# A change to a kernel

A Trainium2 kernel in Tile for eight cores. Each change is traced through the code before it is run; then its result is given, and at the end why.

## The inputs

From the reference program:

~~~python
D_MODEL = 1024
BATCH = 1
SEQ = 1024
DEPTH = 1
CHUNK = 64
HEAD_DIM = 64
A_HEADS = 4
A_LEFT_CHUNKS = 8
A_MAX_REL = 128
B_HEADS = 4
C_HEADS = 4
IDX_HEADS = 4
IDX_DIM = 64
TOPK_MAX = 256
N_BRANCH = 3
MIX_W = 256
D_FF = 2816
CONV_W = 3
Q_BLOCK = 128
ROPE_THETA = 10000.0
EPS = 1e-6
NEG = -1e30
COL_SIZES = (MIX_W, MIX_W, MIX_W,
             MIX_W, MIX_W, MIX_W, B_HEADS,
             MIX_W, HEAD_DIM, HEAD_DIM,
             IDX_HEADS * IDX_DIM, IDX_DIM, IDX_HEADS,
             N_BRANCH * D_MODEL)
N_IN = sum(COL_SIZES)
kernel_name = "hybrid_streaming_encoder"
_drawn_inputs = setup_float32
def setup_float32(seed: int = 0) -> dict:
    key = jax.random.key(0)
    ks = jax.random.split(key, 16)
    f32 = jnp.float32
    nrm = lambda k, shape, s: jax.random.normal(k, shape, f32) * s
    return {
        'x': nrm(ks[0], (BATCH, SEQ, D_MODEL), 1.0),
        'c': nrm(ks[1], (BATCH, D_MODEL), 1.0),
        'w_ada': nrm(ks[2], (DEPTH, D_MODEL, 6 * D_MODEL), D_MODEL ** -0.5),
        'b_ada': nrm(ks[3], (DEPTH, 6 * D_MODEL), 0.01),
        'norm_g': 1.0 + nrm(ks[4], (DEPTH, 4, D_MODEL), 0.05),
        'w_in': nrm(ks[5], (DEPTH, D_MODEL, N_IN), D_MODEL ** -0.5),
        'b_gate': nrm(ks[6], (DEPTH, N_BRANCH, D_MODEL), 0.01),
        'rel_table': nrm(ks[7], (DEPTH, A_HEADS, 2 * A_MAX_REL + 1), 0.2),
        'b_forget': jax.random.uniform(ks[8], (DEPTH, B_HEADS), f32, 1.0, 4.0),
        'w_branch': nrm(ks[9], (DEPTH, N_BRANCH, MIX_W, D_MODEL), MIX_W ** -0.5),
        'w_out': nrm(ks[10], (DEPTH, D_MODEL, D_MODEL), D_MODEL ** -0.5),
        'w_up': nrm(ks[11], (DEPTH, D_MODEL, 2 * D_FF), D_MODEL ** -0.5),
        'conv_w': nrm(ks[12], (DEPTH, CONV_W, D_FF), CONV_W ** -0.5),
        'conv_b': nrm(ks[13], (DEPTH, D_FF), 0.01),
        'w_down': nrm(ks[14], (DEPTH, D_FF, D_MODEL), D_FF ** -0.5),
    }
def setup_float32(seed=0):
    import zlib
    import numpy as np
    out = dict(_drawn_inputs(seed))
    spreads = {}
    factors = {'b_ada': 2.851, 'b_gate': 28.165, 'rel_table': 4.098, 'conv_b': 8.0}
    for name, (base, spread) in spreads.items():
        noise = np.random.default_rng([zlib.crc32(name.encode()), seed]).standard_normal(out[name].shape)
        drawn = base * np.exp(spread * noise) if base else spread * noise
        out[name] = __import__('jax').numpy.asarray(drawn.astype(out[name].dtype))
    for name, factor in factors.items():
        out[name] = (out[name] * factor).astype(out[name].dtype)
    return out
def setup_inputs():
    return {k: jnp.asarray(v).astype(jnp.bfloat16) for k, v in setup_float32(0).items()}
~~~

## The kernel

This version passes the check below. Parts that the changes do not touch are left out, as marked.

~~~python
import numpy as np
import ml_dtypes
from concourse import mybir
import concourse.bass as bass
BF = mybir.dt.bfloat16
F16 = mybir.dt.float16
F32 = mybir.dt.float32
AL = mybir.AluOpType
AF = mybir.ActivationFunctionType
AX = mybir.AxisListType
G8 = [list(range(8))]
NEG = -1e30
NIT = 13
def input_shard_spec():
    return {}
def _consts():
    bf = ml_dtypes.bfloat16
    ident = np.eye(128, dtype=np.float32)
    anti = ident[::-1].copy()
    cb = np.concatenate([ident, anti, np.ones((128, 128), np.float32)], 1).astype(bf)
    tri = np.triu(np.ones((128, 128), np.float32))
    pw = np.tile((2.0 ** -np.arange(0, 32)).astype(np.float32)[None], (128, 1))
# ... lines 23 to 42 left out
    ang = np.tile((pos[:, None] * inv[None]).T, (4, 1))
# ... lines 44 to 60 left out
def kernel(tc, ins, outs):
# ... lines 62 to 69 left out
    dscr = nc.dram_tensor("d_scr", [512], BF)
    pid = nc.sync.partition_id()
    isb = pid // 4
    colh = pid * 64 + isb * 512
    x_d = ins["x"][0]
    win = ins["w_in"][0].rearrange("(k p) n -> p k n", p=128)
    wad = ins["w_ada"][0].rearrange("(k p) n -> p k n", p=128)
    wup = ins["w_up"][0].rearrange("(k p) n -> p k n", p=128)
    wdn = ins["w_down"][0].rearrange("(k p) n -> p k n", p=128)
    wbr = ins["w_branch"][0].rearrange("b (k p) n -> p (b k) n", p=128)
    wou = ins["w_out"][0].rearrange("(k p) n -> p k n", p=128)
    def pool(fn, **kw):
        cm = fn(**kw)
        return cm, cm.__enter__()
    cP, P = pool(tc.sbuf_pool, name="per", bufs=1)
    cZ, ZP = pool(tc.sbuf_pool, name="zone", bufs=1)
    TAGS = {"mT": "a2k", "x1b": "a2k", "yo0": "ysb0", "yo1": "ysb1", "gT": "tg", "hm": "tz", "F": "tz2", "yc": "tz2"}
    def T(shape, dt, name):
        return P.tile(shape, dt, name=name, tag=TAGS.get(name, name))
    def Z(kb, shape, dt, name):
        return ZP.tile(shape, dt, name=name, tag=name, offset=int(kb * 1024))
    cPS, PS = pool(tc.psum_pool, name="psb", bufs=2)
    cPB, PB = pool(tc.psum_pool, name="pss", bufs=4)
    def big(dt=F32, n=1024):
        return PS.tile([128, n], dt, name="big")
    def sml(dt=F32, n=512):
        return PB.tile([128, n], dt, name="sml")
    mm = nc.tensor.matmul
    V = nc.vector
    S = nc.scalar
    g = nc.gpsimd
    SYNC = mybir.DependencyInfo(mybir.DependencyClass.Sync, mybir.DependencyReason.DATA)
    issued = []
    hold = []
    def ld(out, src, nbytes, win_=1 << 20):
        d = nc.sync.dma_start(out=out, in_=src)
        acc = 0
        for i_, b_ in reversed(issued):
            acc += b_
            if acc >= win_:
                tc.add_manual_dep(d.ins, i_.name, SYNC, reason="pace")
                break
        if hold:
            tc.add_manual_dep(d.ins, hold.pop().ins.name, SYNC, reason="pace")
        issued.append((d.ins, nbytes))
        return d
    cMS = tc.manual_schedule()
    cMS.__enter__()
    MB = 1 << 20
# ... lines 119 to 123 left out
    ld(cb[:], cb_d[:, :], 98304)
    ident = cb[:, 0:128]
    anti = cb[:, 128:256]
    onesb = cb[:, 256:384]
    wa1 = Z(32, [128, 8, 256], BF, "wa1")
    ld(wa1[:], wad[:, :, bass.ds(pid * 256, 256)], MB // 2)
    xo = T([128, 1024], BF, "xo")
    ld(xo[:], x_d[bass.ds(pid * 128, 128), :], MB // 4)
    relr = T([1, 257], BF, "relr")
    ld(relr[:], ins["rel_table"][0][bass.ds(pid % 4, 1), :], 514)
    cso = Z(141, [128, 384], F16, "cso")
    wC = Z(44, [128, 8, 712], BF, "wC")
    ld(cso[:], cso_d[bass.ds(pid, 1), :, :].rearrange("a p f -> (a p) f"), 98304, 700000)
    for k in range(0, 4, 2):
        ld(wC[:, k:k + 2, :], win[:, k:k + 2, 1536:2248], 364544, 1500000)
    qcT = T([128, 4, 128], BF, "qcT")
    qiT = T([64, 4, 128], BF, "qiT")
    kvo = T([128, 256], BF, "kvo")
    kvall = Z(88, [128, 8, 256], BF, "kvall")
    kcT = kvall[64:128, :, 0:128]
    kiT = kvall[0:64, :, 0:128]
    lfo = T([128, 8], BF, "lfo")
    lfall = T([128, 8, 8], BF, "lfall")
    lq = T([128, 8], F32, "lq")
    fb32 = T([128, 4], F32, "fb32")
    zk = Z(8, [128, 128], F16, "zk")
    tk1 = Z(9, [128, 128], F16, "tk1")
    tk2 = Z(10, [128, 128], F16, "tk2")
    wi = T([128, 4], F32, "wi")
    zq = Z(4, [128, 512], F16, "zq")
    dw = T([128, 4, 128], BF, "dw")
    tq1 = Z(5, [128, 512], F16, "tq1")
    tq2 = Z(6, [128, 512], F16, "tq2")
    qTa = Z(60, [128, 1024], BF, "qTa")
    kTa = Z(62, [128, 1024], BF, "kTa")
    vh = T([128, 8, 65], BF, "vh")
    drow = T([1, 256], BF, "drow")
    d32 = T([1, 2], F32, "d32")
    drz = T([1, 256], BF, "drz")
    F = T([128, 256], BF, "F")
    V.memset(drz[:], 0.0)
    V.memset(kvo[:, 192:256], 1.0)
    g.memset(qTa[64:96, :], 0.0)
    g.memset(qTa[96:128, :], 1.0)
    g.memset(kTa[64:128, :], 0.0)
# ... lines 169 to 173 left out
    S.activation(out=dum[:, 0:1], in_=mhalf[:, 0:1], func=AF.Tanh)
    P1T = T([128, 88], F32, "P1T")
    p = sml(BF, 1024)
    nc.tensor.transpose(p[:, 0:88], P1[:], ident[0:88, 0:88])
    V.tensor_copy(out=P1T[:], in_=p[:, 0:88])
    ngT, cT, baT = P1T[:, 0:32], P1T[:, 32:40], P1T[:, 40:88]
    cth = T([128, 8], F32, "cth")
    S.activation(out=cth[:], in_=cT, func=AF.Tanh, scale=0.5)
    cact = T([128, 8], BF, "cact")
    ch = T([128, 8], F32, "ch")
    V.tensor_scalar(out=ch[:], in0=cT, scalar1=0.5, scalar2=None, op0=AL.mult)
    V.scalar_tensor_tensor(out=cact[:], in0=cth[:], scalar=1.0, in1=ch[:], op0=AL.add, op1=AL.mult)
    m1 = T([128, 2], F32, "m1")
    p = sml()
    for i in range(7):
        mm(p[:, 0:384], lhsT=ident, rhs=cb[:], start=i == 0, stop=i == 6)
    p = sml()
    for f in range(2):
        for k in range(8):
            mm(p[:, f:f + 1], lhsT=wa1[:, k, f * 128:f * 128 + 128], rhs=cact[:, k:k + 1], start=k == 0, stop=k == 7)
    V.tensor_copy(out=m1[:], in_=p[:, 0:2])
    p = sml()
    for i in range(14):
        mm(p[:, 0:256], lhsT=wa1[:, i % 8, 0:128], rhs=wa1[:, i % 8, :], start=i == 0, stop=i == 13)
    def gather(dst, srcap, pat="R p f -> S p R f", kind="repeat"):
        with tc.collective(replica_groups=G8, shared_outs=[dst], sems=1) as cc:
            (rv,) = cc.sems
            n = cc.remote_dma_broadcast_einops(dst, srcap, remote_sem=rv, **{kind: pat})
            cc.wait_inc(rv, n, acquire=[dst])
    def rstd(out, src, n):
        V.tensor_scalar(out=out, in0=src, scalar1=1.0 / 1024, scalar2=1e-6, op0=AL.mult, op1=AL.add)
        g.tensor_tensor(out=out, in0=out, in1=mhalf[:, 0:n], op=AL.pow)
# ... lines 206 to 210 left out
    xn = Z(0, [128, 1024], BF, "xn")
    with tc.collective(replica_groups=G8, shared_outs=[M1[:]], sems=1) as cc:
        n_ = cc.remote_dma_broadcast_einops(M1[:], m1[:], remote_sem=cc.sems[0], repeat="R p f -> S p R f")
        hold.append(S.activation(out=jq[:], in_=xo[:], func=AF.Square, accum_out=s0[:, 0:1]))
        for k in range(4, 8, 2):
            ld(wC[:, k:k + 2, :], win[:, k:k + 2, 1536:2248], 364544, 1500000)
        rotm = cso[:, 256:384]
        bfo = T([128, 4], BF, "bfo")
        ld(bfo[:], ins["b_forget"][0:1, :].to_broadcast([128, 4]), 1024)
        bg3 = T([3, 128], BF, "bg3")
        ld(bg3[:], ins["b_gate"][0].flatten()[bass.ds(pid * 384, 384)].rearrange("(a f) -> a f", a=3), 768)
        P2 = T([88, 128], BF, "P2")
        fl = T([128, 16], F32, "fl")
        ld(fl[:], fl_d[bass.ds(pid, 1), :, :].rearrange("a p f -> (a p) f"), 8192)
        rstd(s0[:, 1:2], s0[:, 0:1], 1)
        V.tensor_scalar(out=xn[:], in0=xo[:], scalar1=s0[:, 1:2], scalar2=None, op0=AL.mult)
        cc.wait_inc(cc.sems[0], n_, acquire=[M1[:]])
    M1f = M1[:].rearrange("p r f -> p (r f)")
    V.tensor_tensor(out=b1[:], in0=M1f[:, 0:8], in1=baT[:, 0:8], op=AL.add)
    V.tensor_tensor(out=a1[:], in0=M1f[:, 8:16], in1=baT[:, 8:16], op=AL.add)
    V.scalar_tensor_tensor(out=a1[:], in0=a1[:], scalar=1.0, in1=ngT[:, 0:8], op0=AL.add, op1=AL.mult)
    hTo = T([128, 8, 128], BF, "hTo")
    hTh = [Z(16, [128, 8, 512], BF, "hTh0"), Z(24, [128, 8, 512], BF, "hTh1")]
    for q4 in range(4):
        p = sml(BF, 1024)
        for e in range(2):
            k = q4 * 2 + e
            nc.tensor.transpose(p[:, e * 128:e * 128 + 128], xn[:, k * 128:k * 128 + 128], ident)
        for e in range(2):
            k = q4 * 2 + e
            if q4 % 2 == 0:
                S.activation(out=hTo[:, k, :], in_=p[:, e * 128:e * 128 + 128], func=AF.Identity, scale=a1[:, k:k + 1], bias=b1[:, k:k + 1])
            else:
                V.tensor_scalar(out=hTo[:, k, :], in0=p[:, e * 128:e * 128 + 128], scalar1=a1[:, k:k + 1], scalar2=b1[:, k:k + 1], op0=AL.mult, op1=AL.add)
    def qrope(w):
        ws_ = slice(w * 256, w * 256 + 256)
        V.tensor_tensor(out=v2(tq1[:, ws_]), in0=v2(zq[:, ws_]), in1=b2_(cso[:, 0:128]), op=AL.mult)
        p = sml()
        mm(p[:, 0:256], lhsT=rotm, rhs=zq[:, ws_], start=True, stop=True)
        V.tensor_tensor(out=v2(tq2[:, ws_]), in0=v2(p[:, 0:256]), in1=b2_(cso[:, 128:256]), op=AL.mult)
        dst = (qiT, qcT)[w]
        for hf in range(2):
            dv = dst[w * 64:w * 64 + 64].rearrange("p (g e) s -> p g e s", e=2)[:, :, hf, :]
            sl = slice(hf * 64, hf * 64 + 64)
            V.tensor_tensor(out=dv, in0=v2(tq1[sl, ws_]), in1=v2(tq2[sl, ws_]), op=AL.add)
    b2_ = lambda a: a.rearrange("p (g s) -> p g s", g=1).to_broadcast([128, 2, 128])
    v2 = lambda a: a.rearrange("p (g s) -> p g s", g=2)
    with tc.collective(replica_groups=G8, shared_outs=[hTh[0][:], hTh[1][:], kvall[:], lfall[:]], sems=4) as cc:
        def hsend(hf):
            return cc.remote_dma_broadcast_einops(hTh[hf][:], hTo[:, hf * 4:hf * 4 + 4, :].rearrange("p k s -> p (k s)"), remote_sem=cc.sems[hf], repeat="R p f -> S p R f")
        ns = [hsend(0)]
        p = sml()
        pk_ = p[:, 0:128]
        p2_ = sml()
        for k in range(8):
            mm(pk_[0:64, :], lhsT=wC[:, k, 644:708], rhs=hTo[:, k, :], start=k == 0, stop=k == 7, tile_position=(0, 0))
        for k in range(8):
            mm(pk_[64:128, :], lhsT=wC[:, k, 260:324], rhs=hTo[:, k, :], start=k == 0, stop=k == 7, tile_position=(0, 64))
        for k in range(8):
            mm(p2_[:, 0:64], lhsT=hTo[:, k, :], rhs=wC[:, k, 324:388], start=k == 0, stop=k == 7)
        for c0 in (0, 708):
            o_ = 64 if c0 == 0 else 68
            for k in range(8):
                mm(p2_[:, o_:o_ + 4], lhsT=hTo[:, k, :], rhs=wC[:, k, c0:c0 + 4], start=k == 0, stop=k == 7)
        S.activation(out=zk[:], in_=pk_, func=AF.Copy)
        p = sml()
        mm(p[:, 0:128], lhsT=rotm, rhs=zk[:], start=True, stop=True)
        V.tensor_tensor(out=tk1[:], in0=zk[:], in1=cso[:, 0:128], op=AL.mult)
        S.activation(out=kvo[:, 128:192], in_=p2_[:, 0:64], func=AF.Copy)
        S.activation(out=wi[:], in_=p2_[:, 68:72], func=AF.Copy, scale=1.0 / 32)
        V.tensor_tensor(out=tk2[:], in0=p[:, 0:128], in1=cso[:, 128:256], op=AL.mult)
        kadd = V.tensor_tensor(out=kvo[:, 0:128], in0=tk1[:], in1=tk2[:], op=AL.add)
        nkv = cc.remote_dma_broadcast_einops(kvall[:], kvo[:], remote_sem=cc.sems[2], repeat="R p f -> S p R f")
        ns.append(hsend(1))
        V.tensor_copy(out=d32[:, 0:1], in_=relr[:, 256:257])
        V.tensor_scalar(out=drow[:, 0:256], in0=relr[:, 1:257], scalar1=d32[:, 0:1], scalar2=None, op0=AL.subtract)
        def qproj(w):
            p = sml()
            for gi, c0 in (((0, 388), (1, 516)) if w == 0 else ((0, 4), (1, 132))):
                for k in range(8):
                    mm(p[:, gi * 128:gi * 128 + 128], lhsT=wC[:, k, c0:c0 + 128], rhs=hTo[:, k, :], start=k == 0, stop=k == 7)
            S.activation(out=zq[:, w * 256:w * 256 + 256], in_=p[:, 0:256], func=AF.Copy, scale=1.0 if w == 0 else 0.125)
        qproj(0)
        qrope(0)
        V.tensor_tensor(out=fb32[:], in0=p2_[:, 64:68], in1=bfo[:], op=AL.add)
        S.activation(out=lq[:, 0:4], in_=fb32[:], func=AF.Abs)
        S.activation(out=lq[:, 0:4], in_=lq[:, 0:4], func=AF.Exp, scale=-1.0)
        S.activation(out=lq[:, 0:4], in_=lq[:, 0:4], func=AF.Ln, bias=1.0)
        V.scalar_tensor_tensor(out=lq[:, 4:8], in0=fb32[:], scalar=0.0, in1=lq[:, 0:4], op0=AL.min, op1=AL.subtract)
        V.tensor_copy(out=lfo[:, 0:4], in_=lq[:, 4:8])
        V.tensor_tensor(out=lfo[:, 4:8], in0=lq[:, 4:8], in1=lfo[:, 0:4], op=AL.subtract)
        for h in range(4):
            V.tensor_scalar(out=dw[:, h, :], in0=ident, scalar1=wi[:, h:h + 1], scalar2=None, op0=AL.mult)
        qproj(1)
        qrope(1)
        p = sml()
        for i in range(8):
            mm(p[:], lhsT=hTo[:, i % 8, :], rhs=wC[:, i % 8, 4:516], start=i == 0, stop=i == 7)
        cc.wait_inc(cc.sems[2], nkv, acquire=[kvall[:]])
        nlf = cc.remote_dma_broadcast_einops(lfall[:], lfo[:], remote_sem=cc.sems[3], repeat="R p f -> S p R f")
        for hf in range(2):
            cc.wait_inc(cc.sems[hf], ns[hf], acquire=[hTh[hf][:]])
        cc.wait_inc(cc.sems[3], nlf, acquire=[lfall[:]])
    hold.append(kadd)
    adm = T([128, 1024], BF, "adm")
    ld(adm[:], adm_d[bass.ds(pid, 1), :, :].rearrange("a p f -> (a p) f"), MB // 4)
    wqk = Z(142, [128, 8, 128], BF, "wqk")
    ld(wqk[:, :, 0:64], win[:, :, bass.ds(colh, 64)], MB // 4)
    ld(wqk[:, :, 64:128], win[:, :, bass.ds(colh + 256, 64)], MB // 4)
    ld(dscr[256:512].rearrange("(a f) -> a f", a=1), drz[:], 0)
    ld(dscr[0:256].rearrange("(a f) -> a f", a=1), drow[:], 0)
    ld(F[:], bass.AP(tensor=dscr, offset=0, ap=[[1, 128], [1, 256]]), 65536)
    bm = Z(56, [128, 2048], BF, "bm")
    ld(bm[:], bm_d[bass.ds(isb, 1), :, :].rearrange("a p f -> (a p) f"), MB // 2)
    ws = Z(144, [128, 8, 64], BF, "ws")
    ld(ws[:], win[:, :, bass.ds(colh + 512, 64)], MB // 4)
    cf = T([128, 288], F32, "cf")
    ld(cf[:], cf_d[:, :], 147456)
    tri, onesf, pw2 = cf[:, 0:128], cf[:, 128:256], cf[:, 256:288]
    wgl = Z(98, [128, 8, 384], BF, "wgl")
    for k in range(0, 8, 4):
        ld(wgl[:, k:k + 4, :], win[:, k:k + 4, bass.ds(pid * 384 + 2248, 384)], 393216)
    ld(P2[0:22, :], ins["conv_b"][0].rearrange("(k p) -> k p", p=128), 5632)
    ld(P2[22:88, :], ins["conv_w"][0].rearrange("a (k p) -> (a k) p", p=128), 16896)
    wa2 = Z(36, [128, 8, 512], BF, "wa2")
    for k in range(0, 8, 4):
        ld(wa2[:, k:k + 4, :], wad[:, k:k + 4, bass.ds(pid * 512 + 2048, 512)], MB // 2)
    hv = [t_[:].rearrange("p r (k s) -> p r k s", k=4) for t_ in hTh]
    def hT(k, r0, nr):
        return hv[k // 4][:, r0:r0 + nr, k % 4, :]
    def vproj(t):
        p = sml()
        for e in range(4):
            for k in range(8):
                mm(p[:, e * 64:e * 64 + 64], lhsT=hT(k, t + e, 1)[:, 0, :], rhs=ws[:, k, :], start=k == 0, stop=k == 7)
        S.activation(out=vh[:, t:t + 4, 0:64], in_=p[:, 0:256].rearrange("p (e f) -> p e f", e=4), func=AF.Copy)
    rl = Z(0, [128, 4, 1024], BF, "rl")
    def idx(hp, n):
        if n == 0:
            p = big()
            pv = p[:].rearrange("p (e f) -> p e f", e=2)
            ps = [pv[:, 0, :], pv[:, 1, :]]
        else:
            ps = [sml()[:], sml()[:]]
        for e in range(2):
            mm(ps[e], lhsT=qiT[:, hp * 2 + e, :], rhs=kiT[:, n * 4:n * 4 + 4, :], start=True, stop=True)
        o = rl[:, hp * 2:hp * 2 + 2, n * 512:n * 512 + 512]
        for o_, i_ in ([(o, pv)] if n == 0 else [(o[:, 0, :], ps[0]), (o[:, 1, :], ps[1])]):
            if hp == 0:
                S.activation(out=o_, in_=i_, func=AF.Relu)
            else:
                V.tensor_scalar(out=o_, in0=i_, scalar1=0.0, scalar2=None, op0=AL.max)
    idx(0, 0)
    idx(1, 0)
    idx(0, 1)
    idx(1, 1)
    st = T([128, 4], F32, "st")
    mb = T([128, 2], BF, "mb")
    sc = Z(77, [128, 1024], BF, "sc")
    ck = Z(79, [128, 1024], BF, "ck")
    gt = Z(81, [128, 1024], BF, "gt")
    eq = Z(83, [128, 1024], BF, "eq")
    ms = Z(85, [128, 1024], BF, "ms")
    W = T([128, 32], F32, "W")
    f1 = T([128, 8, 4], F32, "f1")
    lf = T([128, 8], F32, "lf")
    pf = T([128, 8], F32, "pf")
    def forget1():
        g.tensor_tensor(out=f1[:], in0=lfall[:, :, 0:4], in1=lfall[:, :, 4:8], op=AL.add)
        g.tensor_tensor(out=f1[:], in0=f1[:], in1=fl[:, 4:8].rearrange("p (a f) -> p a f", a=1).to_broadcast([128, 8, 4]), op=AL.mult)
        g.tensor_tensor(out=f1[:, :, 0:2], in0=f1[:, :, 0:2], in1=f1[:, :, 2:4], op=AL.add)
        g.tensor_tensor(out=lf[:], in0=f1[:, :, 0], in1=f1[:, :, 1], op=AL.add)
    def forget2a():
        V.tensor_tensor_scan(out=pf[:], data0=onesb[:, 0:1].to_broadcast([128, 8]), data1=lf[:], initial=0.0, op0=AL.mult, op1=AL.add)
    forget1()
    forget2a()
    for n in range(2):
        sl = slice(n * 512, n * 512 + 512)
        p = sml()
        for h in range(4):
            mm(p[:], lhsT=dw[:, h, :], rhs=rl[:, h, sl], start=h == 0, stop=h == 3)
        S.activation(out=ck[:, sl], in_=p[:], func=AF.Copy)
        V.tensor_reduce(out=st[:, n:n + 1], in_=ck[:, sl], axis=AX.X, op=AL.max, apply_absolute_value=True)
        if n == 0:
            V.tensor_tensor(out=sc[:, sl], in0=ck[:, sl], in1=adm[:, sl], op=AL.add)
    V.tensor_tensor(out=st[:, 2:3], in0=st[:, 0:1], in1=st[:, 1:2], op=AL.max)
    V.tensor_scalar(out=mb[:, 0:1], in0=st[:, 2:3], scalar1=1.02, scalar2=1e-30, op0=AL.mult, op1=AL.add)
    V.tensor_tensor(out=W[:], in0=pw2, in1=mb[:, 0:1].to_broadcast([128, 32]), op=AL.mult)
    V.tensor_tensor(out=sc[:, sl], in0=ck[:, sl], in1=adm[:, sl], op=AL.add)
    BM, BMT = bm[:, 0:1024], bm[:, 1024:2048]
# ... lines 401 to 410 left out
    jab = Z(48, [128, 1024], BF, "jab")
    tg8 = T([128, 8, 384], BF, "tg")
    tg = tg8[:].rearrange("p r (f s) -> p (r f) s", f=3)
    tgl = Z(92, [128, 8, 384], BF, "tgl")
    bgT = T([128, 3], F32, "bgT")
    def qkproj(n):
        p = sml()
        for k in range(8):
            mm(p[:], lhsT=wqk[:, k, :], rhs=hT(k, n * 4, 4), start=k == 0, stop=k == 7)
        S.activation(out=qTa[0:64, n * 512:n * 512 + 512], in_=p[0:64, :], func=AF.Copy, scale=0.125)
        S.activation(out=kTa[0:64, n * 512:n * 512 + 512], in_=p[64:128, :], func=AF.Copy)
    def forget2():
        p = sml()
        mm(p[:, 0:8], lhsT=tri, rhs=lf[:], start=True, stop=False)
        mm(p[:, 0:8], lhsT=onesf, rhs=pf[:], start=False, stop=True)
        S.activation(out=ncum[:], in_=p[:, 0:8], func=AF.Copy)
        for c in range(3):
            g.tensor_copy(out=c3[:, c, :], in_=ncum[:])
            if c < 2:
                g.tensor_tensor(out=ncum[:], in0=ncum[:], in1=c3[:, c, :], op=AL.subtract)
    def forget3():
        for n in range(2):
            p = sml()
            for t in range(4):
                mm(p[96:99, t * 128:t * 128 + 128], lhsT=c3[:, :, n * 4 + t], rhs=ident, start=True, stop=True, tile_position=(0, 96))
            S.activation(out=kTa[96:99, n * 512:n * 512 + 512], in_=p[96:99, :], func=AF.Copy)
    def bias1():
        p = sml()
        mm(p[:, 0:256], lhsT=anti, rhs=F[:], start=True, stop=True)
        S.activation(out=tz[:], in_=p[:, 0:256], func=AF.Copy, scale=fl[:, 0:1])
        g.tensor_tensor(out=BMT[:, 0:256], in0=BMT[:, 0:256], in1=tz[:], op=AL.add)
    def bias2():
        p = sml(BF, 1024)
        for dl in range(2):
            nc.tensor.transpose(p[:, (1 - dl) * 128:(2 - dl) * 128], tz[:, dl * 128:dl * 128 + 128], ident)
        S.activation(out=tz2[:], in_=p[:, 0:256], func=AF.Copy)
        g.tensor_tensor(out=BM[:, 768:1024], in0=BM[:, 768:1024], in1=tz2[:], op=AL.add)
    def pass1(i):
        w = (i + 1) * 128
        p = big()
        o = (7 - i) * 128
        for n in range(0, w, 512):
            e = min(w, n + 512)
            bs = [(a0, a1) for a0, a1 in ((n, min(e, (i - 3) * 128)), (max(n, (i - 1) * 128), e)) if a1 > a0]
            mm(p[:, n:e], lhsT=qTa[:, i * 128:i * 128 + 128], rhs=kTa[:, n:e], start=True, stop=not bs)
            for q_, (a0, a1) in enumerate(bs):
                mm(p[:, a0:a1], lhsT=ident, rhs=BM[:, o + a0:o + a1], start=False, stop=q_ == len(bs) - 1)
        S.activation(out=abs_[i % 4][:, 0:w], in_=p[:, 0:w], func=AF.Copy)
    def pmax(i):
        w = (i + 1) * 128
        V.tensor_scalar(out=jab[:, 0:w], in0=abs_[i % 4][:, 0:w], scalar1=1.0, scalar2=None, op0=AL.mult, op1=AL.max, accum_out=maxf[:, i:i + 1])
    def negrow(n):
        sl = slice(n * 4, n * 4 + 4)
        V.tensor_scalar(out=negm[:, sl], in0=maxf[:, sl], scalar1=-1.0, scalar2=None, op0=AL.mult)
        p = sml()
        for i in range(4):
            mm(p[64:65, i * 128:i * 128 + 128], lhsT=negm[:, n * 4 + i:n * 4 + i + 1], rhs=ident, start=True, stop=True, tile_position=(0, 64))
        S.activation(out=qTa[64:65, n * 512:n * 512 + 512], in_=p[64:65, :], func=AF.Copy)
    PT = {}
    PTO = [64 * 1024]
    def pass2(j):
        w = (8 - j) * 128
        p = big()
        for n in range(0, w, 512):
            e = min(w, n + 512)
            bs = [(a0, a1) for a0, a1 in ((n, min(e, 256)), (max(n, 512), e)) if a1 > a0]
            mm(p[:, n:e], lhsT=kTa[:, j * 128:j * 128 + 128], rhs=qTa[:, j * 128 + n:j * 128 + e], start=True, stop=not bs)
            for q_, (a0, a1) in enumerate(bs):
                mm(p[:, a0:a1], lhsT=ident, rhs=BMT[:, a0:a1], start=False, stop=q_ == len(bs) - 1)
        pt = Z(PTO[0] / 1024, [128, w], BF, "PT%d" % j)
        PTO[0] += w * 2
        S.activation(out=pt[:], in_=p[:, 0:w], func=AF.Exp)
        PT[j] = pt
    def gates(fc, eng=g):
        for n in range(2):
            p = sml()
            for k in range(8):
                mm(p[:], lhsT=wgl[:, k, fc * 128:fc * 128 + 128], rhs=hT(k, n * 4, 4), start=k == 0, stop=k == 7)
            tv = tgl[:, n * 4:n * 4 + 4, fc * 128:fc * 128 + 128]
            S.activation(out=tv, in_=p[:].rearrange("p (s f) -> p s f", s=4), func=AF.Tanh, scale=0.5, bias=bgT[:, fc:fc + 1])
            if eng is None:
                continue
            eng.tensor_scalar(out=tv, in0=tv, scalar1=1.0, scalar2=None, op0=AL.add)
    def gbias():
        p = sml(BF, 1024)
        nc.tensor.transpose(p[:, 0:3], bg3[0:3, :], ident[0:3, 0:3])
        S.activation(out=bgT[:], in_=p[:, 0:3], func=AF.Copy, scale=0.5)
    m2 = T([128, 4], F32, "m2")
    def m2mm():
        p = sml()
        for f in range(4):
            for k in range(8):
                mm(p[:, f:f + 1], lhsT=wa2[:, k, f * 128:f * 128 + 128], rhs=cact[:, k:k + 1], start=k == 0, stop=k == 7)
        S.activation(out=m2[:], in_=p[:, 0:4], func=AF.Copy)
    def wbload():
        w = Z(136, [128, 6, 1024], BF, "wb")
        for k in range(0, 6, 2):
            ld(w[:, k:k + 2, :], wbr[:, k:k + 2, :], MB // 2)
        return w
    def woload():
        w = Z(120, [128, 8, 1024], BF, "wo")
        for k in range(0, 8, 2):
            ld(w[:, k:k + 2, :], wou[:, k:k + 2, :], MB // 2)
        return w
# ... lines 515 to 517 left out
    V.memset(tt[:, 0:1], 0.0)
    yab = T([128, 8, 64], BF, "yab")
    rc = T([128, 8], F32, "rc")
    pvs = []
    def abpv():
        for hf in range(2):
            p = sml()
            pv = p[:, 0:260].rearrange("p (i d) -> p i d", i=4)
            for i in range(4):
                I = hf * 4 + i
                for j in range(I + 1):
                    mm(pv[:, i, :], lhsT=PT[j][:, (I - j) * 128:(I - j) * 128 + 128], rhs=vh[:, j, :], start=j == 0, stop=j == I)
            pvs.append(pv)
    late = {}
    def fill(i):
        if i == 0:
            qkproj(0)
            forget2()
            bias1()
            qkproj(1)
            bias2()
            forget3()
            for q_ in range(4):
                pass1(q_)
            vproj(0)
            vproj(4)
            late["wo"] = woload()
            late["wb"] = wbload()
        elif i == 5:
            pmax(0)
            pmax(1)
            pass1(4)
            pass1(5)
        elif i == 6:
            pmax(2)
            pmax(3)
            pass1(6)
            pass1(7)
            negrow(0)
            gbias()
            m2mm()
            gates(0)
        elif i == 8:
            pmax(4)
            pmax(5)
            gates(1)
        elif i == 9:
            pmax(6)
            pmax(7)
            negrow(1)
            for j in range(5):
                pass2(j)
    for i in range(NIT):
        V.tensor_scalar(out=ck[:], in0=sc[:], scalar1=tt[:, i:i + 1], scalar2=None, op0=AL.is_ge, op1=AL.add, accum_out=cn[:, i:i + 1])
        V.tensor_scalar(out=dd[:, i:i + 1], in0=cn[:, i:i + 1], scalar1=255.5, scalar2=W[:, i:i + 1], op0=AL.is_ge, op1=AL.mult)
        V.scalar_tensor_tensor(out=tt[:, i + 1:i + 2], in0=dd[:, i:i + 1], scalar=W[:, i + 1:i + 2], in1=tt[:, i:i + 1], op0=AL.subtract, op1=AL.add)
        fill(i)
    wb, wo = late["wb"], late["wo"]
    lohi = T([128, 4], F32, "lohi")
    rem = T([128, 1], F32, "rem")
    V.tensor_tensor(out=lohi[:, 0:1], in0=tt[:, NIT:NIT + 1], in1=W[:, NIT:NIT + 1], op=AL.subtract)
    V.tensor_tensor(out=lohi[:, 1:2], in0=tt[:, NIT:NIT + 1], in1=W[:, NIT:NIT + 1], op=AL.add)
    V.tensor_scalar(out=ck[:], in0=sc[:], scalar1=lohi[:, 0:1], scalar2=None, op0=AL.is_ge, op1=AL.add, accum_out=lohi[:, 2:3])
    for j in range(5, 8):
        pass2(j)
    gates(2, None)
    pre = Z(44, [128, 1024], F16, "pre")
    V.scalar_tensor_tensor(out=eq[:], in0=sc[:], scalar=lohi[:, 1:2], in1=ck[:], op0=AL.is_lt, op1=AL.mult, accum_out=lohi[:, 3:4])
    V.tensor_tensor(out=rem[:], in0=lohi[:, 3:4], in1=lohi[:, 2:3], op=AL.subtract)
    V.tensor_scalar(out=rem[:], in0=rem[:], scalar1=256.5, scalar2=None, op0=AL.add)
    V.tensor_tensor_scan(out=pre[:], data0=onesb[:, 0:1].to_broadcast([128, 1024]), data1=eq[:], initial=0.0, op0=AL.mult, op1=AL.add)
    V.tensor_scalar(out=gt[:], in0=pre[:], scalar1=rem[:, 0:1], scalar2=None, op0=AL.is_gt)
    V.tensor_tensor(out=eq[:], in0=eq[:], in1=gt[:], op=AL.mult)
    V.tensor_tensor(out=ck[:], in0=ck[:], in1=eq[:], op=AL.subtract)
    V.tensor_scalar(out=ms[:], in0=ck[:], scalar1=1.0, scalar2=-NEG, op0=AL.subtract, op1=AL.mult)
    for n in range(2):
        tv = tgl[:, n * 4:n * 4 + 4, 256:384]
        V.tensor_scalar(out=tv, in0=tv, scalar1=1.0, scalar2=None, op0=AL.add)
    fcols = [(c, min(512, 2816 - c)) for c in range(0, 2816, 512)]
    wz = 0.0
    wus = {}
    for part in (2816, 0):
        for c0, cw in fcols:
            w = Z(wz, [128, 8, cw], BF, "wu%d" % int(wz))
            for k in range(0, 8, 4):
                ld(w[:, k:k + 4, :], wup[:, k:k + 4, part + c0:part + c0 + cw], cw * 1024)
            wus[part + c0] = w
            wz += cw / 64
    M2 = T([128, 8, 4], F32, "M2")
    with tc.collective(replica_groups=G8, shared_outs=[tg8[:], M2[:]], sems=2) as cc:
        n0_ = cc.remote_dma_broadcast_einops(M2[:], m2[:], remote_sem=cc.sems[0], repeat="R p f -> S p R f")
        n1_ = cc.remote_dma_broadcast_einops(tg8[:], tgl[:], remote_sem=cc.sems[1], rearrange="R p S f -> S p R f")
        cc.wait_inc(cc.sems[0], n0_, acquire=[M2[:]])
        cc.wait_inc(cc.sems[1], n1_, acquire=[tg8[:]])
    ya2 = T([128, 8, 64], BF, "ya2")
    nm = T([128, 4], F32, "nm")
    rcc = T([128, 4], F32, "rcc")
    yc = T([128, 4, 64], BF, "yc")
    pcs = [Z(104 + 2 * h, [128, 1024], BF, "pc%d" % h) for h in range(4)]
    pts = [Z(112 + 2 * h, [128, 1024], BF, "ptc%d" % h) for h in range(4)]
    def catt(h):
        p = big()
        for n in range(2):
            mm(p[:, n * 512:n * 512 + 512], lhsT=qcT[64:128, h, :], rhs=kcT[:, n * 4:n * 4 + 4, :], start=True, stop=False)
            mm(p[:, n * 512:n * 512 + 512], lhsT=ident, rhs=ms[:, n * 512:n * 512 + 512], start=False, stop=True)
        V.tensor_reduce(out=nm[:, h:h + 1], in_=p[:], axis=AX.X, op=AL.max, negate=True)
        S.activation(out=pcs[h][:], in_=p[:], func=AF.Exp, bias=nm[:, h:h + 1])
    def ctr(h):
        p = sml(BF, 1024)
        for j in range(8):
            nc.tensor.transpose(p[:, j * 128:j * 128 + 128], pcs[h][:, j * 128:j * 128 + 128], ident)
        if h == 2:
            S.activation(out=pts[h][:], in_=p[:], func=AF.Copy)
        else:
            V.tensor_copy(out=pts[h][:], in_=p[:])
    yT = T([128, 6, 128], BF, "yT")
    def cpv(hp):
        p = sml()
        pv = p[:, 0:130].rearrange("p (i d) -> p i d", i=2)
        for e in range(2):
            h = hp * 2 + e
            for j in range(8):
                mm(pv[:, e, :], lhsT=pts[h][:, j * 128:j * 128 + 128], rhs=kvall[:, j, 128:193], start=j == 0, stop=j == 7)
        V.reciprocal(out=rcc[:, hp * 2:hp * 2 + 2], in_=pv[:, :, 64])
        V.tensor_tensor(out=yc[:, hp * 2:hp * 2 + 2, :], in0=pv[:, :, 0:64], in1=rcc[:, hp * 2:hp * 2 + 2].rearrange("p (i a) -> p i a", a=1).to_broadcast([128, 2, 64]), op=AL.mult)
    def cyt(hp):
        p = sml(BF, 1024)
        nc.tensor.transpose(p[:, 0:128], yc[:, hp * 2:hp * 2 + 2, :].rearrange("p h d -> p (h d)"), ident)
        V.tensor_copy(out=yT[:, 4 + hp, :], in_=p[:, 0:128])
    prs = T([128, 8, 128], BF, "prs")
    ysb = [T([128, 512], BF, "ysb0"), T([128, 512], BF, "ysb1")]
    pt_ = T([128, 512], BF, "pt_")
    def bprod(b, half):
        p = sml()
        for f in range(4):
            d = half * 4 + f
            for k in range(2):
                mm(p[:, f * 128:f * 128 + 128], lhsT=wb[:, b * 2 + k, d * 128:d * 128 + 128], rhs=yT[:, b * 2 + k, :], start=k == 0, stop=k == 1)
        return p
    def abranch(half):
        pv = prs[:, half * 4:half * 4 + 4, :].rearrange("p f s -> p (f s)")
        for b in range(2):
            p = bprod(b, half)
            tgv = tg[:, b * 8 + half * 4:b * 8 + half * 4 + 4, :].rearrange("p f s -> p (f s)")
            S.activation(out=ysb[b][:], in_=p[:], func=AF.Copy)
            V.tensor_tensor(out=pv if b == 0 else pt_[:], in0=tgv, in1=ysb[b][:], op=AL.mult)
        V.tensor_tensor(out=pv, in0=pv, in1=pt_[:], op=AL.add)
    Gb = T([128, 2, 1024], BF, "Gb")
    P2T = T([128, 88], F32, "P2T")
    def gbc(w):
        p = big()
        for k in range(8):
            mm(p[:, k * 128:k * 128 + 128], lhsT=G12[:, w * 8 + k:w * 8 + k + 1].to_broadcast([128, 128]), rhs=ident, start=True, stop=True)
        S.activation(out=Gb[:, w, :], in_=p[:], func=AF.Copy)
    catt(0)
    catt(1)
    abpv()
    ctr(0)
    catt(2)
    for hf in range(2):
        pv = pvs[hf]
        V.reciprocal(out=rc[:, hf * 4:hf * 4 + 4], in_=pv[:, :, 64])
        V.tensor_tensor(out=yab[:, hf * 4:hf * 4 + 4, :], in0=pv[:, :, 0:64], in1=rc[:, hf * 4:hf * 4 + 4].rearrange("p (i a) -> p i a", a=1).to_broadcast([128, 4, 64]), op=AL.mult)
    gather(ya2[:], yab[:], "R p S f -> S p R f", "rearrange")
    M2f = M2[:].rearrange("p r f -> p (r f)")
    mod2 = T([128, 32], F32, "mod2")
    g.tensor_tensor(out=mod2[:], in0=M2f, in1=baT[:, 16:48], op=AL.add)
    G12 = T([128, 16], BF, "G12")
    g.tensor_tensor(out=G12[:, 0:8], in0=mod2[:, 0:8], in1=ngT[:, 8:16], op=AL.mult)
    g.tensor_scalar(out=G12[:, 0:8], in0=G12[:, 0:8], scalar1=0.5, scalar2=None, op0=AL.mult)
    g.tensor_tensor(out=G12[:, 8:16], in0=mod2[:, 24:32], in1=ngT[:, 24:32], op=AL.mult)
    a2 = T([128, 8], F32, "a2")
    g.tensor_tensor(out=a2[:], in0=mod2[:, 16:24], in1=ngT[:, 16:24], op=AL.mult)
    g.tensor_tensor(out=a2[:], in0=a2[:], in1=ngT[:, 16:24], op=AL.add)
    b2 = mod2[:, 8:16]
    ctr(1)
    catt(3)
# ... lines 695 to 697 left out
    for k in range(4):
        nc.tensor.transpose(p[:, k * 128:k * 128 + 128], yf[:, k * 128:k * 128 + 128], ident)
    S.activation(out=yT[:, 0:4, :].rearrange("p k s -> p (k s)"), in_=p[:, 0:512], func=AF.Copy)
    ctr(2)
# ... lines 702 to 707 left out
    p = sml(BF, 1024)
    nc.tensor.transpose(p[:, 0:88], P2[:], ident[0:88, 0:88])
    S.activation(out=P2T[:], in_=p[:, 0:88], func=AF.Copy)
    cyt(1)
    S.activation(out=dum[:, 1:2], in_=mhalf[:, 0:1], func=AF.Gelu_apprx_tanh)
# ... lines 713 to 717 left out
        V.tensor_tensor(out=mv, in0=tgv, in1=p[:], op=AL.mult)
        V.tensor_tensor(out=mv, in0=mv, in1=prs[:, half * 4:half * 4 + 4, :].rearrange("p f s -> p (f s)"), op=AL.add)
# ... lines 720 to 732 left out
    def rs(col):
        V.tensor_scalar(out=s2[:, col + 2:col + 3], in0=s2[:, col:col + 1], scalar1=s2[:, col + 1:col + 2], scalar2=1e-6, op0=AL.add, op1=AL.add)
        g.tensor_tensor(out=s2[:, col + 2:col + 3], in0=s2[:, col + 2:col + 3], in1=mhalf[:, 0:1], op=AL.pow)
        return s2[:, col + 2:col + 3]
    def norm2(pys, scale, w):
        S.activation(out=jq[:, hs_[0]], in_=pys[0][:], func=AF.Square, scale=scale, accum_out=s2[:, 0:1])
        S.activation(out=jq[:, hs_[1]], in_=pys[1][:], func=AF.Square, scale=scale, accum_out=s2[:, 1:2])
        V.tensor_tensor(out=yG[:, hs_[0]], in0=pys[0][:], in1=Gb[:, w, hs_[0]], op=AL.mult)
        r = rs(0)
        V.tensor_tensor(out=yG[:, hs_[1]], in0=pys[1][:], in1=Gb[:, w, hs_[1]], op=AL.mult)
        return r
# ... lines 744 to 748 left out
        V.scalar_tensor_tensor(out=x1[:, hs_[n]], in0=yG[:, hs_[n]], scalar=r, in1=xo[:, hs_[n]], op0=AL.mult, op1=AL.add)
        S.activation(out=jq[:, hs_[n]], in_=x1[:, hs_[n]], func=AF.Square, scale=1.0 / 32, accum_out=s2[:, 4 + n:5 + n])
    r2 = rs(4)
    V.tensor_scalar(out=x1b[:, hs_[0]], in0=x1[:, hs_[0]], scalar1=r2, scalar2=None, op0=AL.mult)
    S.activation(out=x1b[:, hs_[1]], in_=x1[:, hs_[1]], func=AF.Copy, scale=r2)
    h2T = T([128, 8, 130], BF, "h2T")
    for k0, k1 in ((0, 4), (4, 7), (7, 8)):
        p = sml(BF, 1024)
        for k in range(k0, k1):
            nc.tensor.transpose(p[:, (k - k0) * 128:(k - k0) * 128 + 128], x1b[:, k * 128:k * 128 + 128], ident)
        for k in range(k0, k1):
            pk = p[:, (k - k0) * 128:(k - k0) * 128 + 128]
# ... lines 761 to 765 left out
    V.tensor_copy(out=hl[:].rearrange("p (k c) -> p k c", c=2), in_=h2T[:, :, 128:130])
# ... lines 767 to 777 left out
    for c0, cw in fcols:
        w = wus[2816 + c0]
        nf = cw // 128
        p = PB.tile([128, 512], F32, name="pf_")
# ... lines 782 to 784 left out
        S.activation(out=gT[:, c0 // 128:c0 // 128 + nf, :].rearrange("p f s -> p (f s)"), in_=p[:, 0:cw], func=AF.Copy)
# ... lines 786 to 788 left out
    V.tensor_tensor(out=hm[:], in0=hall[:], in1=fl[:, 8:16].rearrange("p (r a) -> p r a", a=1).to_broadcast([128, 8, 16]), op=AL.mult)
    hs = T([128, 16], F32, "hs")
    V.tensor_reduce(out=hs[:], in_=hm[:].rearrange("p r f -> p f r"), axis=AX.X, op=AL.add)
    V.tensor_copy(out=h2T[:, :, 0:2], in_=hs[:].rearrange("p (k c) -> p k c", c=2))
    pys = [PS.tile([128, 512], F32, name="py_") for n in range(2)]
    cvs = {}
    def wdown(fs, ns=(0, 1)):
        for f in fs:
            for n in ns:
                mm(pys[n][:], lhsT=uT[:, f, :], rhs=wd[:, f, n * 512:n * 512 + 512], start=f == 0, stop=f == 21)
    def gelu(ci, eng):
        c0, cw = fcols[ci]
        nf = cw // 128
        gl = Z(142 + (ci % 2), [128, 4, 128], BF, "gl%d" % ci)
        S.activation(out=gl[:, 0:nf, :], in_=cvs[ci][:, 0:nf, :], func=AF.Gelu_apprx_tanh)
        eng.tensor_tensor(out=uT[:, c0 // 128:c0 // 128 + nf, :], in0=gl[:, 0:nf, :], in1=gT[:, c0 // 128:c0 // 128 + nf, :], op=AL.mult)
    for ci, (c0, cw) in enumerate(fcols):
# ... lines 806 to 811 left out
        for f in range(nf):
            p = PB.tile([128, 512], F32, name="pf_")
# ... lines 814 to 837 left out
        V.scalar_tensor_tensor(out=yo[:], in0=yG[:, hs_[n]], scalar=r, in1=x1[:, hs_[n]], op0=AL.mult, op1=AL.add)
        yos.append(yo)
    with tc.collective(replica_groups=G8, shared_outs=[fin[:]], sems=2) as cc:
        ns = [cc.remote_dma_broadcast_einops(fin[:, n, :, :], yos[n][:], remote_sem=cc.sems[n], repeat="R p f -> S p R f") for n in range(2)]
        for n in range(2):
            cc.wait_inc(cc.sems[n], ns[n], acquire=[fin[:, n, :, :]])
    for n in range(2):
        nc.sync.dma_start(out=ov[:, :, hs_[n]], in_=fin[:, n, :, :])
# ... lines 846 to 848 left out
~~~

## The check

Each version is built for the chip and then run in the instruction-level simulator with its race detector on. The run must end, and the outputs must be finite and agree with the reference within bounds. A version can fail by a data race, a semaphore race, a deadlock, NaN or inf, wrong values, a read of memory that it has not written, or a refusal by the build. The simulator fills memory that was never written with NaN and refuses most reads of bytes that still belong to an earlier tile. Tile gives a tile its slot at its first write; tiles of one tag take their slots in the order in which the code first writes them, while other ready work may be reordered; a deadlock over slots is found when the kernel is built.

## Change 1, to the kernel above

~~~diff
--- before.py
+++ after.py
@@ -280,6 +280,7 @@
         S.activation(out=wi[:], in_=p2_[:, 68:72], func=AF.Copy, scale=1.0 / 32)
         V.tensor_tensor(out=tk2[:], in0=p[:, 0:128], in1=cso[:, 128:256], op=AL.mult)
         kadd = V.tensor_tensor(out=kvo[:, 0:128], in0=tk1[:], in1=tk2[:], op=AL.add)
+        V.tensor_tensor(out=fb32[:], in0=p2_[:, 64:68], in1=bfo[:], op=AL.add)
         nkv = cc.remote_dma_broadcast_einops(kvall[:], kvo[:], remote_sem=cc.sems[2], repeat="R p f -> S p R f")
         ns.append(hsend(1))
         V.tensor_copy(out=d32[:, 0:1], in_=relr[:, 256:257])
@@ -291,21 +292,19 @@
                     mm(p[:, gi * 128:gi * 128 + 128], lhsT=wC[:, k, c0:c0 + 128], rhs=hTo[:, k, :], start=k == 0, stop=k == 7)
             S.activation(out=zq[:, w * 256:w * 256 + 256], in_=p[:, 0:256], func=AF.Copy, scale=1.0 if w == 0 else 0.125)
         qproj(0)
-        qrope(0)
-        V.tensor_tensor(out=fb32[:], in0=p2_[:, 64:68], in1=bfo[:], op=AL.add)
         S.activation(out=lq[:, 0:4], in_=fb32[:], func=AF.Abs)
         S.activation(out=lq[:, 0:4], in_=lq[:, 0:4], func=AF.Exp, scale=-1.0)
         S.activation(out=lq[:, 0:4], in_=lq[:, 0:4], func=AF.Ln, bias=1.0)
+        qrope(0)
+        for h in range(4):
+            V.tensor_scalar(out=dw[:, h, :], in0=ident, scalar1=wi[:, h:h + 1], scalar2=None, op0=AL.mult)
         V.scalar_tensor_tensor(out=lq[:, 4:8], in0=fb32[:], scalar=0.0, in1=lq[:, 0:4], op0=AL.min, op1=AL.subtract)
         V.tensor_copy(out=lfo[:, 0:4], in_=lq[:, 4:8])
         V.tensor_tensor(out=lfo[:, 4:8], in0=lq[:, 4:8], in1=lfo[:, 0:4], op=AL.subtract)
-        for h in range(4):
-            V.tensor_scalar(out=dw[:, h, :], in0=ident, scalar1=wi[:, h:h + 1], scalar2=None, op0=AL.mult)
         qproj(1)
-        qrope(1)
-        p = sml()
-        for i in range(8):
-            mm(p[:], lhsT=hTo[:, i % 8, :], rhs=wC[:, i % 8, 4:516], start=i == 0, stop=i == 7)
+        p = sml()
+        for i in range(4):
+            mm(p[:], lhsT=hTo[:, i % 8, :], rhs=wC[:, i % 8, 4:516], start=i == 0, stop=i == 3)
         cc.wait_inc(cc.sems[2], nkv, acquire=[kvall[:]])
         nlf = cc.remote_dma_broadcast_einops(lfall[:], lfo[:], remote_sem=cc.sems[3], repeat="R p f -> S p R f")
         for hf in range(2):
@@ -314,6 +313,9 @@
     hold.append(kadd)
     adm = T([128, 1024], BF, "adm")
     ld(adm[:], adm_d[bass.ds(pid, 1), :, :].rearrange("a p f -> (a p) f"), MB // 4)
+    wgl = Z(98, [128, 8, 384], BF, "wgl")
+    for k in range(0, 8, 4):
+        ld(wgl[:, k:k + 4, :], win[:, k:k + 4, bass.ds(pid * 384 + 2248, 384)], 393216)
     wqk = Z(142, [128, 8, 128], BF, "wqk")
     ld(wqk[:, :, 0:64], win[:, :, bass.ds(colh, 64)], MB // 4)
     ld(wqk[:, :, 64:128], win[:, :, bass.ds(colh + 256, 64)], MB // 4)
@@ -327,9 +329,6 @@
     cf = T([128, 288], F32, "cf")
     ld(cf[:], cf_d[:, :], 147456)
     tri, onesf, pw2 = cf[:, 0:128], cf[:, 128:256], cf[:, 256:288]
-    wgl = Z(98, [128, 8, 384], BF, "wgl")
-    for k in range(0, 8, 4):
-        ld(wgl[:, k:k + 4, :], win[:, k:k + 4, bass.ds(pid * 384 + 2248, 384)], 393216)
     ld(P2[0:22, :], ins["conv_b"][0].rearrange("(k p) -> k p", p=128), 5632)
     ld(P2[22:88, :], ins["conv_w"][0].rearrange("a (k p) -> (a k) p", p=128), 16896)
     wa2 = Z(36, [128, 8, 512], BF, "wa2")
@@ -364,6 +363,7 @@
     idx(1, 0)
     idx(0, 1)
     idx(1, 1)
+    qrope(1)
     st = T([128, 4], F32, "st")
     mb = T([128, 2], BF, "mb")
     sc = Z(77, [128, 1024], BF, "sc")
@@ -481,8 +481,8 @@
         PTO[0] += w * 2
         S.activation(out=pt[:], in_=p[:, 0:w], func=AF.Exp)
         PT[j] = pt
-    def gates(fc, eng=g):
-        for n in range(2):
+    def gates(fc, ns_=(0, 1), eng=g):
+        for n in ns_:
             p = sml()
             for k in range(8):
                 mm(p[:], lhsT=wgl[:, k, fc * 128:fc * 128 + 128], rhs=hT(k, n * 4, 4), start=k == 0, stop=k == 7)
@@ -531,6 +531,8 @@
     late = {}
     def fill(i):
         if i == 0:
+            gbias()
+            gates(0, (0,))
             qkproj(0)
             forget2()
             bias1()
@@ -554,13 +556,10 @@
             pass1(6)
             pass1(7)
             negrow(0)
-            gbias()
-            m2mm()
-            gates(0)
+            gates(0, (1,))
         elif i == 8:
             pmax(4)
             pmax(5)
-            gates(1)
         elif i == 9:
             pmax(6)
             pmax(7)
@@ -580,7 +579,10 @@
     V.tensor_scalar(out=ck[:], in0=sc[:], scalar1=lohi[:, 0:1], scalar2=None, op0=AL.is_ge, op1=AL.add, accum_out=lohi[:, 2:3])
     for j in range(5, 8):
         pass2(j)
-    gates(2, None)
+    gates(1, (0,))
+    abpv()
+    gates(1, (1,))
+    m2mm()
     pre = Z(44, [128, 1024], F16, "pre")
     V.scalar_tensor_tensor(out=eq[:], in0=sc[:], scalar=lohi[:, 1:2], in1=ck[:], op0=AL.is_lt, op1=AL.mult, accum_out=lohi[:, 3:4])
     V.tensor_tensor(out=rem[:], in0=lohi[:, 3:4], in1=lohi[:, 2:3], op=AL.subtract)
@@ -590,25 +592,10 @@
     V.tensor_tensor(out=eq[:], in0=eq[:], in1=gt[:], op=AL.mult)
     V.tensor_tensor(out=ck[:], in0=ck[:], in1=eq[:], op=AL.subtract)
     V.tensor_scalar(out=ms[:], in0=ck[:], scalar1=1.0, scalar2=-NEG, op0=AL.subtract, op1=AL.mult)
-    for n in range(2):
-        tv = tgl[:, n * 4:n * 4 + 4, 256:384]
-        V.tensor_scalar(out=tv, in0=tv, scalar1=1.0, scalar2=None, op0=AL.add)
-    fcols = [(c, min(512, 2816 - c)) for c in range(0, 2816, 512)]
-    wz = 0.0
-    wus = {}
-    for part in (2816, 0):
-        for c0, cw in fcols:
-            w = Z(wz, [128, 8, cw], BF, "wu%d" % int(wz))
-            for k in range(0, 8, 4):
-                ld(w[:, k:k + 4, :], wup[:, k:k + 4, part + c0:part + c0 + cw], cw * 1024)
-            wus[part + c0] = w
-            wz += cw / 64
-    M2 = T([128, 8, 4], F32, "M2")
-    with tc.collective(replica_groups=G8, shared_outs=[tg8[:], M2[:]], sems=2) as cc:
-        n0_ = cc.remote_dma_broadcast_einops(M2[:], m2[:], remote_sem=cc.sems[0], repeat="R p f -> S p R f")
-        n1_ = cc.remote_dma_broadcast_einops(tg8[:], tgl[:], remote_sem=cc.sems[1], rearrange="R p S f -> S p R f")
-        cc.wait_inc(cc.sems[0], n0_, acquire=[M2[:]])
-        cc.wait_inc(cc.sems[1], n1_, acquire=[tg8[:]])
+    for hf in range(2):
+        pv = pvs[hf]
+        V.reciprocal(out=rc[:, hf * 4:hf * 4 + 4], in_=pv[:, :, 64])
+        V.tensor_tensor(out=yab[:, hf * 4:hf * 4 + 4, :], in0=pv[:, :, 0:64], in1=rc[:, hf * 4:hf * 4 + 4].rearrange("p (i a) -> p i a", a=1).to_broadcast([128, 4, 64]), op=AL.mult)
     ya2 = T([128, 8, 64], BF, "ya2")
     nm = T([128, 4], F32, "nm")
     rcc = T([128, 4], F32, "rcc")
@@ -662,6 +649,7 @@
             S.activation(out=ysb[b][:], in_=p[:], func=AF.Copy)
             V.tensor_tensor(out=pv if b == 0 else pt_[:], in0=tgv, in1=ysb[b][:], op=AL.mult)
         V.tensor_tensor(out=pv, in0=pv, in1=pt_[:], op=AL.add)
+    M2 = T([128, 8, 4], F32, "M2")
     Gb = T([128, 2, 1024], BF, "Gb")
     P2T = T([128, 88], F32, "P2T")
     def gbc(w):
@@ -671,14 +659,26 @@
         S.activation(out=Gb[:, w, :], in_=p[:], func=AF.Copy)
     catt(0)
     catt(1)
-    abpv()
+    gates(2, (0,), V)
     ctr(0)
     catt(2)
-    for hf in range(2):
-        pv = pvs[hf]
-        V.reciprocal(out=rc[:, hf * 4:hf * 4 + 4], in_=pv[:, :, 64])
-        V.tensor_tensor(out=yab[:, hf * 4:hf * 4 + 4, :], in0=pv[:, :, 0:64], in1=rc[:, hf * 4:hf * 4 + 4].rearrange("p (i a) -> p i a", a=1).to_broadcast([128, 4, 64]), op=AL.mult)
+    gates(2, (1,), V)
+    fcols = [(c, min(512, 2816 - c)) for c in range(0, 2816, 512)]
+    wz = 0.0
+    wus = {}
+    for part in (2816, 0):
+        for c0, cw in fcols:
+            w = Z(wz, [128, 8, cw], BF, "wu%d" % int(wz))
+            for k in range(0, 8, 4):
+                ld(w[:, k:k + 4, :], wup[:, k:k + 4, part + c0:part + c0 + cw], cw * 1024)
+            wus[part + c0] = w
+            wz += cw / 64
     gather(ya2[:], yab[:], "R p S f -> S p R f", "rearrange")
+    with tc.collective(replica_groups=G8, shared_outs=[tg8[:], M2[:]], sems=2) as cc:
+        n0_ = cc.remote_dma_broadcast_einops(M2[:], m2[:], remote_sem=cc.sems[0], repeat="R p f -> S p R f")
+        n1_ = cc.remote_dma_broadcast_einops(tg8[:], tgl[:], remote_sem=cc.sems[1], rearrange="R p S f -> S p R f")
+        cc.wait_inc(cc.sems[0], n0_, acquire=[M2[:]])
+        cc.wait_inc(cc.sems[1], n1_, acquire=[tg8[:]])
     M2f = M2[:].rearrange("p r f -> p (r f)")
     mod2 = T([128, 32], F32, "mod2")
     g.tensor_tensor(out=mod2[:], in0=M2f, in1=baT[:, 16:48], op=AL.add)
~~~

### Trace

1. Hunks in order.
 - `fb32` add moved up to just after `kadd`; reads PSUM `p2_[:, 64:68]` and `bfo`.
 - Softplus activations on `lq` now precede `qrope(0)`; the `dw` loop precedes the `lfo` ops; `qrope(1)` is removed from the collective; the filler matmul loop shrinks from 8 to 4.
 - `wgl` (zone 98 KiB) and its two loads move ahead of `wqk`.
 - `qrope(1)` is reinserted after `idx(1, 1)`; touches `zq`, `tq1`, `tq2`, `cso`, one `sml` bank, `qcT`.
 - `gates` gains `ns_`; `gbias()` and `gates(0, (0,))` go to `fill(0)`, `gates(0, (1,))` to `fill(6)`; `m2mm` and `gates(1)` go after the search loop.
 - After `pass2(5..7)`: `gates(1, (0,))`, `abpv()`, `gates(1, (1,))`, `m2mm()`.
 - `wu` loads and the `tg8`/`M2` collective move below the `catt` calls; the `yab` normalisation moves above them; `M2` is declared later.
 - `gates(2, ..., V)` is split around `ctr(0)` and `catt(2)`.

2. `fb32` early. `p2_` columns 64 to 67 come from the `c0 == 0` matmuls, written before. `bfo` was loaded in the previous collective block. VectorE reads one PSUM operand, which is legal. All clear.

3. The `lq` order. Abs, Exp and Ln each read the value written by the previous line; `lq[:, 4:8]` still reads `lq[:, 0:4]` after Ln. `dw` reads `wi`, written by the `S.activation(out=wi[:], ...)` above. Closed by those lines.

4. Filler. `start=i == 0, stop=i == 3` with `range(4)`: the first and last flags match the count. The result is never read.

5. `wgl` moved. It occupies 98 to 104 KiB (8·384·2 = 6144 bytes). `tgl` ends at 98 and `pcs` starts at 104. Nothing earlier printed lies there. The load order on SP changes pacing only.

6. `qrope(1)` after the four `idx` calls. Question: do its operands still exist there? Byte ranges of the zone:
 - `zq = Z(4, [128, 512], F16)`: 4096 to 5120.
 - `tq1 = Z(5, ...)`: 5120 to 6144. `tq2 = Z(6, ...)`: 6144 to 7168.
 - `rl = Z(0, [128, 4, 1024], BF, "rl")`: 4·1024·2 = 8192 bytes, so 0 to 8192.
 So `rl` lies over all three. `rl` is first written by `idx(0, 0)`, whose `S.activation(out=o_, ...)` writes `rl[:, 0:2, 0:512]`. Before the change, the last reader of `zq`, `tq1` and `tq2` was `qrope(1)` inside the collective, well before `idx`. Now `qproj(1)` writes `zq[:, 256:512]`, then `idx` writes `rl`, and only then does `qrope(1)` read `zq` through `V.tensor_tensor(out=v2(tq1[:, ws_]), in0=v2(zq[:, ws_]), ...)` and `mm(p[:, 0:256], lhsT=rotm, rhs=zq[:, ws_], ...)`.

7. What does an overlap like this lead to? The slot goes to `rl` at its first write, and the older tile is released only after all of its accessors. The unchanged kernel shows the same pattern in a harmless form: the last `wu` tile spans 84 to 88 KiB over `ms` (85 to 87), its load is written before `catt` reads `ms`, and the load simply waits on the SP queue, on which `catt` does not depend. So `rl`'s first write waits until `qrope(1)` has finished with `zq`, `tq1` and `tq2`.

8. Can `qrope(1)` finish first? By engine queue in code order:
 - ACT: `idx(0,0)` relu into `rl` waits.
 - VectorE: `idx(1,0)` `V.tensor_scalar(out=o_, ...)` also writes `rl`, so it waits too; the `tq1` multiply of `qrope(1)` stands behind it. The Trainium skill's PSUM page gives the VectorE queue as strict FIFO.
 - The multiply that would release `zq` is behind the write that needs the release. This is a cycle in code order.

9. Could reordering of ready work lift `qrope(1)` ahead of the stuck `idx` writes? The kernel enters `tc.manual_schedule()`, which points to code order, but test the freer case. `qrope(1)` needs `p = sml()`. The `sml` tag has `bufs=4`. In code order the `sml` tiles are: `qproj(1)`, the filler, then `idx(0,1)` with two (`ps = [sml()[:], sml()[:]]`), `idx(1,1)` with two, then the `qrope(1)` tile. Tiles of one tag are first written in code order, so the four `idx` banks are taken before `qrope(1)`'s tile, filling all four slots. Each is released only by its relu, which writes `rl`. `rl` waits for `zq`; `zq` waits for the `rotm` matmul on `zq[:, 256:512]`; that matmul waits for an `sml` bank. The cycle therefore closes on slots alone, whatever the engine order.

10. Is there an escape through `big`? `idx(0,0)` and `idx(1,0)` use the `PS` pool with 2 bufs, separate from `sml`; they do not free an `sml` slot. `qrope(0)` uses the same `zq` tile earlier, which does not release it. No escape there.

11. Remaining places, briefly. `gbias()` in `fill(0)` reads `bg3`, loaded earlier, and writes `bgT` before `gates(0, (0,))` uses it. The call `gates(2, (0,), V)` matches the new signature, and each `tv` still receives its plus one exactly once: default `g` for chunks 0 and 1, `V` for 2.

12. `abpv` moved. `PT[0..7]` exist after `pass2(5..7)`; `vh` was written in `fill(0)`. Its two `sml` tiles stay held until the reciprocal on VectorE; `gates(1, (1,))` and `m2mm` use the other two slots, each freed by ACT, so progress is possible.

13. The `wu` loads now follow `gates(2, (1,), V)`, the last reader of `hTh` at 16 to 32 KiB. The last `wu` tile still overlaps `ms`, read later by `catt(3)`; only the SP queue waits. `M2` is declared before the collective that fills it, and `tg8`, `m2` and `tgl` are all written earlier in the code. The waits `cc.wait_inc` for both sems move with their block, ahead of `M2f`.

14. Weighing. The only fault found is the move of `qrope(1)` past `idx`, with `rl` covering `zq`, `tq1` and `tq2`. It holds on every schedule: `rl` needs `zq` released, `zq` needs an `sml` bank, and all four banks wait for `rl`. If the overlap were not guarded by a slot wait, `qrope(1)` would instead read bytes now owned by `rl`, a stale-tile read; the slot rule makes the cycle the likelier form. The forecast is a deadlock over slots, found when the kernel is built.

Verdict before the run: it deadlocks (chance of passing: 4 in 100).

### Result

The version deadlocked.

~~~text
concourse.bass_interp.DeadlockException: Deadlock detected!
Tile rl_405 (needed by I-409, InstActivation from kernel.py::359) is waiting for a slot of tag 'rl' (without tag= or offset=, a tile's tag is its name) of pool 'zone' (bufs=1); live tiles on the bytes of that tag's free slots: tq1_141, tq2_142, zq_139.
Tile sml_427 (needed by I-428, InstMatmult from kernel.py::249) is waiting for a slot of tag 'sml' (without tag= or offset=, a tile's tag is its name) of pool 'pss' (bufs=4); all of that tag's slots are held by sml_414, sml_415, sml_420, sml_421.
Tile wb_649 (needed by I-650, InstDMACopy from kernel.py::105) is waiting for a slot of tag 'wb' (without tag= or offset=, a tile's tag is its name) of pool 'zone' (bufs=1); live tiles on the bytes of that tag's free slots: cso_122, wqk_388, ws_396.
If the tiles on a line above must be live at the same time, raise bufs= for their tag or give some of them another tag.
If tiles on the same bytes must be live at the same time, give one of them other bytes, for example with offset= or a larger ring window.
Core 0, ins I-418, InstActivation from kernel.py::359 deadlocked waiting for instruction I-409, InstActivation from kernel.py::359 to start in instruction I-418
Core 0, ins I-419, InstActivation from kernel.py::359 deadlocked waiting for instruction I-418, InstActivation from kernel.py::359 to start in instruction I-419
Core 0, ins I-424, InstTensorScalarPtr from kernel.py::361 deadlocked waiting for instruction I-413, InstTensorScalarPtr from kernel.py::361 to start in instruction I-424
Core 0, ins I-425, InstTensorScalarPtr from kernel.py::361 deadlocked waiting for instruction I-424, InstTensorScalarPtr from kernel.py::361 to start in instruction I-425
Core 0, ins I-426, InstTensorTensor from kernel.py::247 deadlocked waiting for instruction I-425, InstTensorScalarPtr from kernel.py::361 to start in instruction I-426
[cut]
~~~

## Trying a fix

Steps 6 and 9 found it: rl_405 waits for zq_139, tq1_141 and tq2_142, while qrope(1)'s sml_427 waits for the four idx banks. The wb_649 line follows, through cso_122. The deferred qrope(1) needs its three tiles on bytes outside rl's 0 to 8192.

~~~diff
--- before.py
+++ after.py
@@ -151,8 +151,8 @@
     tk2 = Z(10, [128, 128], F16, "tk2")
     wi = T([128, 4], F32, "wi")
-    zq = Z(4, [128, 512], F16, "zq")
+    zq = Z(11, [128, 512], F16, "zq")
     dw = T([128, 4, 128], BF, "dw")
-    tq1 = Z(5, [128, 512], F16, "tq1")
-    tq2 = Z(6, [128, 512], F16, "tq2")
+    tq1 = Z(12, [128, 512], F16, "tq1")
+    tq2 = Z(13, [128, 512], F16, "tq2")
     qTa = Z(60, [128, 1024], BF, "qTa")
     kTa = Z(62, [128, 1024], BF, "kTa")
~~~

The tiles now fill 11 to 14 KiB, between tk2, which ends at 10.25, and hTh at 16. The relus can write rl and free the idx banks, and then qrope(1) releases cso. Later wu tiles on these bytes are written after qrope(1). The zone grows by nothing. The risks are a tile placed there in a left-out line and a second fault in the moved gates or collectives; both look smaller than the fault cured. Chance of passing: 82 in 100.

The patched version passed the check.

The patched version passed in the simulator and was not run on a chip. The patch cures the fault: `zq`, `tq1` and `tq2` no longer share bytes with `rl`, and `qrope(1)` stays below the `idx` calls. It gives up no part of the change. That no left-out line's tile stands in the way at 11 to 14 KiB was a guess, which the run bears out. The printed code shows no other place to mend.

## Why change 1 failed

The case turns on one rule: of zone tiles placed by offset whose bytes overlap, Tile keeps the first writes in program order, and the later tile waits for the last use of the earlier ones. The offsets put `rl` over `zq`, `tq1` and `tq2`, and `rl` is the later tile because its first write, in `idx(0, 0)`, comes after theirs. In the passing kernel `qrope(1)` stood inside the collective, before `idx(0, 0)`, so program order released its tiles first.

The build stops while the instructions are being ordered, so no program exists and nothing reaches a chip.

The trace in hindsight. The forecast was right and the cause is the real one. Step 6 decided it with the byte ranges; steps 8 and 9 named the two cycles, on the engine queues and on the slots.

Step 1 is too wide in "below the catt calls": the `wu` loads and the collective now stand below `catt(0)` to `catt(2)` but above `catt(3)`. Step 3 is wrong that Abs reads the value of the previous line: it reads `fb32`, written further up, before the `kvall` send. Step 12 is wrong in "until the reciprocal": the multiply into `yab` after it also reads `pv`, so the two banks are held until that multiply is done. Step 13 is wrong to list `tg8` among the tiles written earlier: it is only declared earlier, and the collective fills it.

Step 9's appeal to `tc.manual_schedule()` was a guess that the bank count made unnecessary. The pass of the patched version, which keeps the moved `abpv` and loads, settles the doubt over them for the simulator.

To carry over. When a change moves the last reader of a tile at a fixed zone offset past other code, list every tile whose bytes overlap it and is first written before the new place. Such a first write waits for the moved reader, which is harmless unless the reader in turn waits for that write, for example through data, through an engine queue or through pool slots held behind it.
